# A change to a kernel

A Trainium2 kernel in raw Bass. Each change is traced through the code before it is run; then its result is given, and at the end why.

## The inputs

From the reference program:

~~~python
D_MODEL = 1024
BATCH = 1
SEQ = 1024
DEPTH = 1
CHUNK = 64
EPS = 1e-6
GDN_HEADS = 8
GDN_DK = 64
GDN_DV = 64
CONV_K = 4
GDN_QK = GDN_HEADS * GDN_DK
GDN_V = GDN_HEADS * GDN_DV
GDN_CONV_W = 2 * GDN_QK + GDN_V
FOX_HEADS = 8
FOX_DH = 64
FOX_W = FOX_HEADS * FOX_DH
Q_BLOCK = 128
N_BRANCH = 2
SPLIT_SIZES = (GDN_CONV_W, GDN_V, GDN_HEADS, GDN_HEADS,
               FOX_W, FOX_W, FOX_W, FOX_W, FOX_HEADS,
               N_BRANCH * D_MODEL)
D_IN = sum(SPLIT_SIZES)
kernel_name = "hybrid_gdn_fox_gated_merge"
_drawn_inputs = setup_inputs
def setup_inputs(seed: int = 0) -> dict:
    key = jax.random.key(seed)
    ks = jax.random.split(key, 20)
    f32 = jnp.float32
    nrm = lambda k, shape, scale: jax.random.normal(k, shape, f32) * scale
    gain = lambda k, shape: 1.0 + 0.02 * jax.random.normal(k, shape, f32)
    dt = jnp.exp(jax.random.uniform(ks[5], (DEPTH, GDN_HEADS), f32,
                                    math_log(0.001), math_log(0.1)))
    return {
        'x': jax.random.normal(ks[0], (BATCH, SEQ, D_MODEL), f32),
        'norm_w': gain(ks[1], (DEPTH, D_MODEL)),
        'w_in': nrm(ks[2], (DEPTH, D_MODEL, D_IN), D_MODEL ** -0.5),
        'gate_b': nrm(ks[3], (DEPTH, N_BRANCH * D_MODEL), 0.02),
        'conv_w': nrm(ks[4], (DEPTH, CONV_K, GDN_CONV_W), CONV_K ** -0.5),
        'a_log': jnp.log(jax.random.uniform(ks[6], (DEPTH, GDN_HEADS), f32, 1.0, 16.0)),
        'dt_bias': dt + jnp.log(-jnp.expm1(-dt)),
        'gdn_norm_w': gain(ks[7], (DEPTH, GDN_DV)),
        'f_bias': 2.0 + 0.1 * jax.random.normal(ks[8], (DEPTH, FOX_HEADS), f32),
        'fox_qn_w': gain(ks[9], (DEPTH, FOX_DH)),
        'fox_kn_w': gain(ks[10], (DEPTH, FOX_DH)),
        'fox_on_w': gain(ks[11], (DEPTH, FOX_DH)),
        'w_up_gdn': nrm(ks[12], (DEPTH, GDN_V, D_MODEL), GDN_V ** -0.5),
        'w_up_fox': nrm(ks[13], (DEPTH, FOX_W, D_MODEL), FOX_W ** -0.5),
        'w_out': nrm(ks[14], (DEPTH, D_MODEL, D_MODEL), D_MODEL ** -0.5),
        'final_norm_w': gain(ks[15], (D_MODEL,)),
    }
def setup_inputs(seed=0):
    import zlib
    import numpy as np
    out = dict(_drawn_inputs(seed))
    spreads = {}
    factors = {'norm_w': 3.235,
     'gate_b': 8.0,
     'gdn_norm_w': 8.0,
     'f_bias': 3.153,
     'fox_qn_w': 8.0,
     'fox_kn_w': 8.0,
     'fox_on_w': 8.0,
     'final_norm_w': 2.86}
    for name, (base, spread) in spreads.items():
        noise = np.random.default_rng([zlib.crc32(name.encode()), seed]).standard_normal(out[name].shape)
        drawn = base * np.exp(spread * noise) if base else spread * noise
        out[name] = __import__('jax').numpy.asarray(drawn.astype(out[name].dtype))
    for name, factor in factors.items():
        out[name] = (out[name] * factor).astype(out[name].dtype)
    return out
~~~

## The kernel

This version passes the check below. Parts that the changes do not touch are left out, as marked.

~~~python
import math
from contextlib import ExitStack
import concourse.bass as bass
from concourse import mybir
F32 = mybir.dt.float32
F32R = mybir.dt.float32r
I32 = mybir.dt.int32
ALU = mybir.AluOpType
ACT = mybir.ActivationFunctionType
ds = bass.ds
P = 128
HALF = 512
EPS = 1e-6
NEG = -1e30
LN_MAX = 1e18
DH = 64
C = 64
LN_SCALE = -0.5 * math.log(64.0)
def program(nc, x, norm_w, w_in, gate_b, conv_w, a_log, dt_bias, gdn_norm_w, f_bias,
            fox_qn_w, fox_kn_w, fox_on_w, w_up_gdn, w_up_fox, w_out, final_norm_w, out):
    _, S, D = x.shape
    H = a_log.shape[1]
    KT = D // P
    NT = S // P
    PAIRS = H // 2
    CONV = conv_w.shape[1]
    QKV = conv_w.shape[2]
    HW = H * DH
    COL_Z = QKV
    COL_B = COL_Z + HW
    COL_A = COL_B + H
    COL_FOX = COL_A + H
    COL_F = COL_FOX + 4 * HW
    COL_GATE = COL_F + H
    QKV_T = QKV // P
    N_GDN = QKV_T + PAIRS
    N_FOX = 4 * PAIRS
    assert COL_A == COL_B + H and H == 8
    assert S == 2 * HALF and NT == 8 and KT == 8 and PAIRS == 4 and QKV_T == 12
    w_view = w_in[0].rearrange("(k p) n -> p k n", p=P)
    up_view = [w_up_gdn[0].rearrange("(k p) n -> p k n", p=P), w_up_fox[0].rearrange("(k p) n -> p k n", p=P)]
    rows_dram = nc.dram_tensor("rows_scratch", [3, H, S], F32, kind="Internal").ap()
    y_dram = nc.dram_tensor("y_scratch", [PAIRS * P, S], F32, kind="Internal").ap()
    m_dram = nc.dram_tensor("m_scratch", [D, S], F32, kind="Internal").ap()
    fox_dram = nc.dram_tensor("fox_scratch", [(N_FOX + PAIRS) * P, S], F32, kind="Internal").ap()
    ln_dram = nc.dram_tensor("ln_scratch", [2, H, S], F32, kind="Internal").ap()
    er_dram = nc.dram_tensor("er_scratch", [H, S], F32, kind="Internal").ap()
    fr_dram = nc.dram_tensor("fr_scratch", [PAIRS, 2, 2, S], F32, kind="Internal").ap()
    kk_dram = nc.dram_tensor("kk_scratch", [P, C, C], F32, kind="Internal").ap()
    ee_dram = nc.dram_tensor("ee_scratch", [P, C, C], F32, kind="Internal").ap()
    tt_dram = nc.dram_tensor("tt_scratch", [P, C, C], F32, kind="Internal").ap()
    kk_tile = kk_dram.rearrange("(h t c) j i -> t (c j) h i", h=H, c=2)
    ee_heads = ee_dram.rearrange("(b a x) j i -> b a j x i", b=2, a=PAIRS)
    tt_chunk = tt_dram.rearrange("(b a x) j i -> b x j a i", b=2, a=PAIRS)
    ctx = ExitStack()
    with ctx:
        def sem(name):
            return ctx.enter_context(nc.semaphore(name))
        def sb(name, shape, dt=F32, where=ctx):
            return where.enter_context(nc.sbuf_tensor(name, shape, dt))
        pj = ctx.enter_context(nc.psum_tensor("pj", [P, 2, HALF], F32))
# ... lines 62 to 67 stand in the diff
        w_hi = sb("w_hi", [P, 2, KT, P], F32R)
        w_lo = sb("w_lo", [P, 2, KT, P], F32R)
        ident = sb("ident", [P, P])
        blk_ones = sb("blk_ones", [P, P])
        cst = sb("cst", [P, P])
        vecs = sb("vecs", [P, 16])
        eps_t = vecs[:, 0:1]
# ... lines 75 to 81 stand in the diff
        w_hi_done = sem("w_hi_done")
        w_ready = sem("w_ready")
        pj_done = sem("pj_done")
        pj_free = sem("pj_free")
        SMALL_DMAS = 2
        def load_w(sp, m, col, slot):
            if not (isinstance(m, int) and m < 2):
                sp.wait_ge(w_ready, m - 1)
            sp.dma_start(w_raw[:, slot], w_view[:, :, ds(col, P)]).then_inc(w_loaded[slot], 16)
        def loads_of(m2, slot):
            return 16 * (m2 + 1) + (16 * (SMALL_DMAS - 1) if slot == 0 else 0)
        def split_hi(act, m, m2, slot):
            act.wait_ge(w_loaded[slot], loads_of(m2, slot))
            if not (isinstance(m, int) and m < 2):
                act.wait_ge(pj_done, 2 * (m - 1))
            nc.scalar.activation(w_hi[:, slot], w_raw[:, slot], ACT.Copy).then_inc(w_hi_done, 1)
        def split_lo(dve, m, slot):
            dve.wait_ge(w_hi_done, m + 1)
            nc.vector.tensor_tensor(w_lo[:, slot], w_raw[:, slot], w_hi[:, slot].bitcast(F32),
                                    ALU.subtract).then_inc(w_ready, 1)
        def project(pe, n, slot, half, k, banks=2):
            if k == 0:
                if half == 0:
                    pe.wait_ge(w_ready, n + 1)
                pe.wait_ge(pj_free, 2 * n + half + 3 - banks)
            o = pj[:, half * (banks - 1)]
            cols = slice(HALF * half, HALF * half + HALF)
            nc.tensor.matmul(o, w_hi[:, slot, k], h_hi[:, k, cols], start=(k == 0), stop=False)
            nc.tensor.matmul(o, w_hi[:, slot, k], h_lo[:, k, cols], start=False, stop=False)
            last = nc.tensor.matmul(o, w_lo[:, slot, k], h_hi[:, k, cols], start=False, stop=(k == KT - 1))
            if k == KT - 1:
                last.then_inc(pj_done, 1)
        outer = ctx.enter_context(ExitStack())
        qkv = sb("qkv", [P, QKV_T, S], where=outer)
        zg = sb("zg", [P, PAIRS, S], where=outer)
        st = outer.enter_context(ExitStack())
        big = sb("big", [P, C * C], where=st)
        att = sb("att", [P, C * C], where=st)
        xc = sb("xc", [P, CONV - 1 + S], where=st)
        ebuf = sb("ebuf", [P, S], where=st)
        rows_in = sb("rows_in", [P, P], where=st)
        stat = sb("stat", [P, NT], where=st)
        mq = sb("mq", [P, 4, C], where=st)
        rr = sb("rr", [P, 3, C], where=st)
        tokq = sb("tokq", [P, 3, C], where=st)
        tok3 = sb("tok3", [P, 4, 2 * NT, PAIRS], where=st)
        gl = sb("gl", [P, 2 * NT, PAIRS], where=st)
        glr = sb("glr", [P, 1, C], where=st)
        glv = sb("glv", [P, 1], where=st)
        state = sb("state", [P, 3, PAIRS, DH], where=st)
        qt, kt, vt = (qkv[:, PAIRS * n:PAIRS * (n + 1)] for n in range(3))
        xt, xs = qkv[:, 0:NT], qkv[:, NT:NT + 4]
        nw_row, nw_col = ebuf[0:KT, 0:P], ebuf[:, P:P + KT]
        nw_bc = pc[:, :, :].rearrange("p a s -> p (a s)")
        u_row, e_row, sp_row, keep_row = (big[:, S * n:S * n + S] for n in range(4))
        crow = att[:, 0:S]
        k_sq = zg[:, :, :]
        q_sq = att[:, :].rearrange("p (a s) -> p a s", a=PAIRS)
        kk_st = att[:, :].rearrange("p (a s) -> p a s", a=PAIRS)[:, 2:4]
        lnrow = tmp[:, :]
        fst = xc[:, CONV - 1:].rearrange("p (a s) -> p a s", a=2)
        tm = zg[:, :, :].rearrange("p a (j i) -> p (a j) i", i=C)
        dk = big[:, :].rearrange("p (j i) -> p j i", i=C)
        de = att[:, :].rearrange("p (j i) -> p j i", i=C)
        ktail = big[:, :].rearrange("p (x a d) -> p x a d", x=2 * NT, a=PAIRS)
        at = att[:, :].rearrange("p (x a i) -> p x a i", x=2 * NT, a=PAIRS)
        tinv = tmp[:, :].rearrange("p (n c a i) -> p n c a i", n=2, c=2, a=PAIRS)
        from_keys = mq[:, :, :]
        zeroed = sem("zeroed")
        masks = sem("masks")
        x_loaded = [sem(f"x_loaded{t}") for t in range(NT)]
        nw_step = sem("nw_step")
        rstd_step = sem("rstd_step")
        xs_done = sem("xs_done")
        x_turned = sem("x_turned")
        h_hi_done = sem("h_hi_done")
        h_done = sem("h_done")
        vec_step = sem("vec_step")
        row_act = sem("row_act")
        row_dve = sem("row_dve")
# ... lines 162 to 261 left out
        with nc.Block() as block:
# ... lines 263 to 387 left out
            def _(pool):
# ... lines 389 to 394 left out
                link(nc.gpsimd.memset(ident[:, :], 0.0))
                link(nc.gpsimd.affine_select(ident[:, :], ident[:, :], pattern=[[-1, P]], base=0,
# ... lines 397 to 399 left out
                link(nc.gpsimd.memset(blk_ones[:, :], 0.0))
                link(nc.gpsimd.memset(blk_ones[0:DH, 0:DH], 1.0))
                link(nc.gpsimd.memset(blk_ones[DH:P, DH:P], 1.0))
                link(nc.gpsimd.memset(sel[:, :], 0.0))
                link(nc.gpsimd.memset(sel[0:DH, 0:1], 1.0))
                nc.gpsimd.memset(sel[DH:P, 1:2], 1.0).then_inc(masks, 1)
# ... lines 406 to 649 left out
            def _(dve):
                nc.vector.memset(vecs[:, :], 0.0).then_inc(vec_step, 1)
# ... lines 652 to 704 left out
                nc.vector.tensor_copy(cst[:, :], pa[:, 0, 0:P]).then_inc(vec_step, 1)
# ... lines 706 to 720 left out
                def conv(n):
                    dve.wait_ge(pj_free, 2 * n + 4)
                    y = qkv[:, TILE_M[n]]
                    for d in range(CONV):
                        col = (CONV - 1 - d) * QKV_T + TILE_M[n]
                        tap = cst[:, col:col + 1]
# ... lines 727 to 763 left out
                for n in range(1, N_CONV + 1):
                    conv(n)
                    if n == 7:
                        dve.wait_ge(masks, 2)
                        nc.vector.tensor_tensor(glr[:, 0], ident[:, 0:DH], ident[:, DH:P], ALU.add)
# ... lines 769 to 890 left out
            def _(pe):
                pe.wait_ge(masks, 2)
                def turn_x(t):
                    pe.wait_ge(xs_done, t + 1)
                    for b in range(2):
                        if t >= 2:
                            pe.wait_ge(h_done, 2 * t + b - 1)
                        for k in range(4):
                            last = nc.tensor.transpose(turn_banks[t % 2][:, b, k * P:(k + 1) * P],
                                                       xs[:, t % 4, (4 * b + k) * P:(4 * b + k + 1) * P], ident[:, :])
# ... lines 901 to 917 left out
                nc.tensor.transpose(pj[:, 1, 0:KT], nw_row, ident[0:KT, 0:KT]).then_inc(nw_step, 1)
                pe.wait_ge(nw_step, 18)
                for k in range(KT):
                    last = nc.tensor.transpose(nw_bc[:, P * k:P * k + P], nw_col[:, k:k + 1].broadcast_to((P, P)), ident[:, :])
# ... lines 922 to 951 left out
                nc.tensor.transpose(pa[:, 0, 0:P], rows_in[:, :], ident[:, :]).then_inc(x_turned, 1)
# ... lines 953 to 960 left out
                def head_sums(n, src):
# ... lines 962 to 965 left out
                    for half in range(2):
                        for p in range(PAIRS):
                            last = nc.tensor.matmul(pa[32 * p:32 * p + 32, half], sel[:, :],
# ... lines 969 to 985 left out
                for n in range(2, N_CONV + 1):
# ... lines 987 to 994 left out
                    if n == 11:
                        pe.wait_ge(tokq_done, 5)
                        pe.wait_ge(kk_out, 4)
                        perm = ident[:, :].rearrange("p (b a n) -> p b n a", b=2, a=PAIRS)
# ... lines 999 to 1005 left out
                        last = nc.tensor.matmul(pc[:, 1, 0:C].rearrange("p (n a) -> p a n", a=PAIRS), blk_ones[:, :],
# ... lines 1007 to 1010 left out
                for n in range(N_Z, N_G):
                    project_tile(n)
                    if KQ_AT <= n < KQ_AT + NT:
# ... lines 1014 to 1025 left out
                        for x in (2 * t, 2 * t + 1):
                            for p in (0, 2, 1, 3):
                                for b in range(2):
                                    last = nc.tensor.matmul(pa[half_rows(side(b, p)), p // 2, chunk_cols(2 * (x % 2) + p % 2)],
                                                            kt[half_rows(b), p, chunk_cols(x)], ident[half_rows(b), half_rows(b)],
                                                            start=True, stop=True)
                        last.then_inc(k_turned, 1)
                        for x in (2 * t, 2 * t + 1):
                            for p in range(PAIRS):
                                for b in range(2):
                                    last = nc.tensor.transpose(pc[half_rows(0), b, chunk_cols(PAIRS * (x % 2) + p)],
                                                               vt[half_rows(b), p, chunk_cols(x)], ident[half_rows(b), half_rows(b)])
# ... lines 1038 to 1055 left out
                    else:
                        pe.wait_ge(au_mm, x)
                    for p in range(PAIRS):
                        for b in range(2):
                            keys = nc.tensor.matmul(pb[half_rows(b), 0, chunk_cols(p)], kt[half_rows(b), p, cols],
                                                    now[half_rows(b), p], start=True, stop=True)
                            queries = nc.tensor.matmul(o_banks(t)[half_rows(1 - b), p // 2, chunk_cols(2 * (p % 2) + c)],
                                                       now[half_rows(b), p], qt[half_rows(b), p, cols],
                                                       start=(c == 0 and p % 2 == 0), stop=False, skip_group_check=True)
                    keys.then_inc(ks_mm, 1)
                    queries.then_inc(qs_mm, 1)
                def through(t, c):
                    x = 2 * t + c
                    pe.wait_ge(tt_loaded[t % 2], 64 * (t // 2) + 64)
                    pe.wait_ge(r_step, 2 * x + 2)
                    for p in (0, 2, 1, 3):
                        for b in range(2):
                            last = nc.tensor.matmul(pb[half_rows(side(b, p)), p // 2, U_COL + DH * (p % 2):U_COL + DH * (p % 2) + DH],
                                                    tinv[half_rows(b), t % 2, c, p],
                                                    vt[half_rows(b), p, chunk_cols(x)], start=True, stop=True)
                    last.then_inc(u_mm, 1)
                def from_values(t, c):
                    x = 2 * t + c
                    cols = chunk_cols(x)
                    pe.wait_ge(u_done, x + 1)
                    pe.wait_ge(qs_mm, x + 1)
                    for p in range(PAIRS):
                        for b in range(2):
                            rows = half_rows(side(b, p))
                            states = nc.tensor.matmul(pb[half_rows(b), p // 2, S_COL + DH * (p % 2):S_COL + DH * (p % 2) + DH],
                                                      ktail[rows, x, p], vt[rows, p, cols],
                                                      start=True, stop=True)
                            outs = nc.tensor.matmul(o_banks(t)[half_rows(1 - b), p // 2, chunk_cols(2 * (p % 2) + c)], vt[rows, p, cols],
                                                    at[rows, x, p], start=False, stop=True, skip_group_check=True)
                    states.then_inc(su_mm, 1)
                    outs.then_inc(au_mm, 1)
                def o_sums(t):
                    pe.wait_ge(o_out, 2 * t + 2)
                    nc.tensor.matmul(o_banks(t)[:, 0], blk_ones[:, :], vt[:, :, tok_cols(t)], start=True, stop=True).then_inc(ossq_mm, 1)
                for t in range(NT):
                    fill(1)
                    from_state(t, 0)
                    fill(2)
                    if t:
                        o_sums(t - 1)
                    through(t, 0)
                    fill(1)
                    from_values(t, 0)
                    fill(2)
                    from_state(t, 1)
                    fill(2)
                    through(t, 1)
                    fill(2)
                    from_values(t, 1)
                    fill(2)
                o_sums(NT - 1)
                fill(KT)
                assert done[0] == 2 * (N3 - N_G) * KT + KT
        st.close()
        outer.close()
        fa = sb("fa", [P, KT, S])
        rv = sb("rv", [P, 2, S])
        with ExitStack() as late:
            ohl = sb("ohl", [P, KT, 2, D], F32R, where=late)
            fn_bc = sb("fn_bc", [P, D], where=late)
            fstat = sb("fstat", [P, 2, 3], where=late)
        st = ctx.enter_context(ExitStack())
        mst = sb("mst", [P, HALF], where=st)
        gate = sb("gate", [P, HALF], where=st)
        identr = sb("identr", [P, DH], F32R, where=st)
        maskr = sb("maskr", [P, P], F32R, where=st)
        mask_swap = sb("mask_swap", [P, P], F32R, where=st)
        mcol = sb("mcol", [P, P], where=st)
        ccol = sb("ccol", [P, H * NT], where=st)
        usq = sb("usq", [P, HALF], where=st)
        fk = sb("fk", [P, S], where=st)[:, :]
        fac = sb("fac", [P, HALF], where=st)
        lift = sb("lift", [P, HALF], F32R, where=st)
        up_hi = sb("up_hi", [P, 2, PAIRS, P], F32R, where=st)
        up_lo = sb("up_lo", [P, 2, PAIRS, P], F32R, where=st)
# ... lines 1136 to 1150 stand in the diff
        total = [[fa[:, 4 + n, HALF * b:HALF * b + HALF] for b in range(2)] for n in range(2)]
        merged = fa
        rbc, rbc_k = rv[:, 0], rv[:, 1]
        gate_b1, mst_b1 = fa[:, 5, 0:HALF], fa[:, 6, 0:HALF]
        v_tok = rv[:, 1].rearrange("p (t d) -> p t d", d=P)
        wo_raw = rv
        fq = tmp[:, :]
        q_hi, q_lo, k_hi, k_lo = (qk[:, n] for n in range(4))
        fv = w_raw[:, 1].rearrange("p k n -> p (k n)")
        yb_raw = [fq, fk, rbc, u_buf]
        yb_hi, yb_lo = ya_hi, ya_lo
        score_banks = ((pa[:, 0], pb[:, 0]), (pa[:, 1], pc[:, 0]))
        pv_bank = pc[:, 1]
        side_bank = pb[:, 1]
        xo = w_raw[:, :, :, :].rearrange("p a k n -> p a (k n)")
        m_hi, m_lo = h_hi, h_lo
        banks = (pj, pa, pb, pc)
        up_banks = (pa[:, 0], pa[:, 1], pb[:, 0], pb[:, 1], pc[:, 0], pc[:, 1])
        v_loaded = sem("v_loaded")
        fz_loaded = sem("fz_loaded")
        c_rows = sem("c_rows")
        c_loaded = [sem("c_loaded0"), sem("c_loaded1")]
        const_made = sem("const_made")
        ya_hi_done = sem("ya_hi_done")
        ya_ready = sem("ya_ready")
        up_loaded = sem("up_loaded")
        up_hi_done = sem("up_hi_done")
        up_ready = sem("up_ready")
        up_done = sem("up_done")
        up_free = sem("up_free")
        ngb_done = sem("ngb_done")
        gate_act = sem("gate_act")
        gate_plus = sem("gate_plus")
        m_stored = sem("m_stored")
        fsq_done = sem("fsq_done")
        fsum_mm = sem("fsum_mm")
        frow_act = sem("frow_act")
        frow_stored = sem("frow_stored")
        rq_loaded = sem("rq_loaded")
        rk_loaded = sem("rk_loaded")
        f_normed = sem("f_normed")
        qk_hi = sem("qk_hi")
        qk_lo = sem("qk_lo")
        z_act = sem("z_act")
        z_step = sem("z_step")
        v_turned = sem("v_turned")
        v_out = sem("v_out")
        max_mm = sem("max_mm")
        c_turned = sem("c_turned")
        score_mm = [sem("score_mm0"), sem("score_mm1")]
        m_read = [sem("m_read0"), sem("m_read1")]
        p_exp = [sem("p_exp0"), sem("p_exp1")]
        rt_mm = sem("rt_mm")
        r_made = sem("r_made")
        acc_done = sem("acc_done")
        pv_mm = sem("pv_mm")
        usq_done = sem("usq_done")
        den_mm = sem("den_mm")
        den_sq = sem("den_sq")
        ss_mm = sem("ss_mm")
        t_act = sem("t_act")
        u_step = sem("u_step")
        yb_done = sem("yb_done")
        y_stored = [sem("y_stored0"), sem("y_stored1")]
        yb_loaded = sem("yb_loaded")
        yb_hi_done = sem("yb_hi_done")
        yb_ready = sem("yb_ready")
        ma_loaded = [sem("ma_loaded0"), sem("ma_loaded1")]
        up2_read = sem("up2_read")
        wo_loaded = [sem("wo_loaded0"), sem("wo_loaded1")]
        o_hi_done = sem("o_hi_done")
        o_ready = sem("o_ready")
        m_hi_done = sem("m_hi_done")
        m_ready = sem("m_ready")
        xo_loaded = [sem("xo_loaded0"), sem("xo_loaded1")]
        fn_loaded = sem("fn_loaded")
        out_mm = sem("out_mm")
        sum_done = sem("sum_done")
        LAST_SUMS = (1, 2, 5)
        last_banks = (banks[3][:, 0], banks[3][:, 1, 0:2 * P], banks[0][:, 1, 0:2 * P])
# ... lines 1231 to 1298 left out
        with nc.Block() as block:
# ... lines 1300 to 1433 left out
            def _(act):
# ... lines 1435 to 1469 left out
                def gate_exp(v, psum, dst):
                    act.wait_ge(pj_done, 2 * N3 + v + 1)
                    nc.scalar.activation(dst, psum, ACT.Exp, bias=ngb[:, v // 2:v // 2 + 1], scale=-1.0).then_inc(pj_free, 1)
# ... lines 1473 to 1543 left out
                for hh in range(2):
                    nc.scalar.activation(identr[head_rows(hh), :], ident[head_rows(hh), head_rows(hh)], ACT.Copy)
                    nc.scalar.activation(mask_swap[head_rows(hh), :], mst[head_rows(1 - hh), 0:P], ACT.Copy)
                nc.scalar.activation(maskr[:, :], mst[:, 0:P], ACT.Copy).then_inc(const_made, 2)
                nc.scalar.activation(onesr[:, :], ones[:, :], ACT.Copy).then_inc(const_made, 1)
# ... lines 1549 to 1703 left out
            def _(dve):
                nc.vector.tensor_scalar(ngb[:, :], cst[:, 64:64 + 2 * KT], -1.0, None, ALU.mult).then_inc(ngb_done, 1)
                nc.vector.memset(ones[:, :], 1.0).then_inc(ngb_done, 1)
                nc.vector.memset(mcol[:, :], 0.0).then_inc(ngb_done, 1)
                nc.vector.scalar_tensor_tensor(pick[:, :], ident[:, 0:4], -1.0, ident[:, DH:DH + 4], ALU.mult,
# ... lines 1709 to 1743 left out
                def row_max(p, i):
# ... lines 1745 to 1748 left out
                    for hh in range(2):
# ... lines 1750 to 1760 left out
                        start = 3e38 if first else mpart[:, hh:hh + 1]
                        end = mcol[:, DH * hh + b % 4:DH * hh + b % 4 + 1] if last else mpart[:, hh:hh + 1]
# ... lines 1763 to 1991 left out
            def _(pe):
# ... lines 1993 to 2041 left out
                def head_sums(p):
# ... lines 2043 to 2046 left out
                    for n in range(4):
                        last = nc.tensor.matmul(side_bank[32 * n:32 * n + 32], sel[:, :], src[n // 2][:, half_cols(n % 2)],
# ... lines 2049 to 2073 left out
                def turn_max(p, h):
# ... lines 2075 to 2085 left out
                    nc.tensor.matmul(side_bank[:, 0:P], mcol[:, :], ident[:, :], start=True, stop=True).then_inc(rt_mm, 1)
                def key_scores(p, v):
# ... lines 2088 to 2100 left out
                    for hh in range(2):
                        last = nc.tensor.matmul(bank(u, hh)[:, cols], onesr[head_rows(hh), :].broadcast_to([DH, P]),
# ... lines 2103 to 2144 left out
                def square_sums(p, h):
# ... lines 2146 to 2151 left out
                    nc.tensor.matmul(side_bank, blk_ones[:, :], usq[:, :], start=True, stop=True).then_inc(ss_mm, 1)
                def turn_values(p, h):
# ... lines 2154 to 2161 left out
                    for t in range(4):
                        last = nc.tensor.transpose(side_bank[:, P * t:P * t + P], fv[:, P * (4 * h + t):P * (4 * h + t) + P],
                                                   ident[:, :])
# ... lines 2165 to 2173 left out
                nc.tensor.transpose(side_bank[:, 0:H * NT], mst[0:H * NT, P:2 * P], ident[0:H * NT, 0:H * NT]).then_inc(c_turned, 1)
# ... lines 2175 to 2284 left out
        st.close()
# ... lines 2286 to 2303 left out
~~~

## The check

Each version is built for the chip and then run in the instruction-level simulator with its race detector on. The run must end, and the outputs must be finite and agree with the reference within bounds. A version can fail by a data race, a semaphore race, a deadlock, NaN or inf, wrong values, a read of memory that it has not written, or a refusal by the build. The simulator fills memory that was never written with NaN and refuses most reads of bytes that still belong to an earlier tile.

## Change 1, to the kernel above

~~~diff
--- before.py
+++ after.py
@@ -62,6 +62,7 @@
         pa = ctx.enter_context(nc.psum_tensor("pa", [P, 2, HALF], F32))
         pb = ctx.enter_context(nc.psum_tensor("pb", [P, 2, HALF], F32))
         pc = ctx.enter_context(nc.psum_tensor("pc", [P, 2, HALF], F32))
+        sel = sb("sel", [P, 32])
         h_hi = sb("h_hi", [P, KT, S], F32R)
         h_lo = sb("h_lo", [P, KT, S], F32R)
         w_raw = sb("w_raw", [P, 2, KT, P])
@@ -75,7 +76,8 @@
         gdn_nw = vecs[:, 1:2]
         fox_nw = {"q": vecs[:, 2:3], "k": vecs[:, 3:4], "o": vecs[:, 4:5]}
         sgn, bias_raw, bias_s, alog_raw, coef = (vecs[:, 5 + n:6 + n] for n in range(5))
-        sel = sb("sel", [P, 32])
+        onesr = sb("onesr", [P, 1], F32R)
+        sb("spare", [P, 8])
         tmp = sb("tmp", [P, S])
         consts_loaded = sem("consts_loaded")
         w_loaded = [sem("w_loaded0"), sem("w_loaded1")]
@@ -1136,15 +1138,13 @@
         ya_hi = sb("ya_hi", [P, PAIRS, S], F32R, where=st)
         ya_lo = sb("ya_lo", [P, PAIRS, S], F32R, where=st)
         up_raw = sb("up_raw", [P, PAIRS, P], where=st)
-        mpart = sb("mpart", [P, 2], where=st)
-        onesr = sb("onesr", [P, 1], F32R, where=st)
-        ngb = sb("ngb", [P, 2 * KT], where=st)
         with ExitStack() as own:
             qk = sb("qk", [P, 4, S], F32R, where=own)
         ma = sb("ma", [P, 2, S], where=st)
         gates = sb("gates", [P, 4, HALF], where=st)
         up_side = ma[:, 0, 0:PAIRS * P].rearrange("p (k n) -> p k n", n=P)
         SIDE = 32
+        mpart, ngb = vecs[:, 5:7], cst[:, 0:2 * KT]
         pick, ones = vecs[:, 10:14], vecs[:, 14:15]
         c_all, u_buf, fz = fa[:, 0:2], fa[:, 6], fa[:, 7]
         weight = [[fa[:, 2 + n, HALF * b:HALF * b + HALF] for b in range(2)] for n in range(2)]
~~~

### Trace

1. The diff, hunk by hunk.
 - Hunk 1: `sel` [P,32] (128 bytes per partition) is allocated before `h_hi`.
 - Hunk 2: the old place of `sel` now holds `onesr` [P,1] F32R and an unnamed `spare` [P,8]. Both belong to `ctx`.
 - Hunk 3: `mpart`, `onesr` and `ngb` leave the `st` stack of the second phase. `mpart` becomes `vecs[:, 5:7]` and `ngb` becomes `cst[:, 0:2 * KT]`. No semaphore, wait, PSUM bank or loop changes.

2. Does the first phase still fit? Bytes per partition:
 - `h_hi` and `h_lo` take 65536, the three weight buffers 24576, `ident`, `blk_ones` and `cst` 1536, `vecs` 64, `sel` 128, `tmp` 4096. The sum is 95936.
 - `qkv` adds 49152 and `zg` 16384, giving 161472. `big` and `att` bring 194240.
 - `xc` 4108, `ebuf` 4096, `rows_in` 512, `stat` 32, `mq` 1024, `rr` 768, `tokq` 768, `tok3` 1024, `gl` 256, `glr` 256, `glv` 4 and `state` 3072 bring 210160.
 - The change adds 36 (64 if each tensor is padded to 32), so at most 210224 plus about 50 of older padding. The Trainium skill's SBUF page gives about 208 KiB usable, 212992. It fits on the printed allocations.

3. Does the second phase fit? Before: 95936 + `fa` 32768 + `rv` 8192 = 136896. `st` up to `up_raw` is 59392, the three small tensors 76, and `ma` plus `gates` (or `qk`) 16384, giving 212748. After: 136932 + 59392 + 16384 = 212708, or 212736 with padding. The total falls, so space closes.

4. Moving `ma` and `gates` down 76 bytes (128 with padding) changes what they share with the `late` tensors. Does a new pair overlap?
 - Relative to the end of `rv`: `ohl` 0..65536, `fn_bc` 65536..69632, `fstat` 69632..69656.
 - Before, with padding: `ma` 59520..67712, `gates[:, 0]` 67712..69760. `fstat` lay in `gates[:, 0]`.
 - After: `ma` 59392..67584, `gates[:, 0]` 67584..69632, `gates[:, 1]` from 69632. `fstat` now lies in `gates[:, 1]`.
 - `fstat`'s use is left out. By its name and by `sum_done`, it belongs to the final norm, which follows the output product over the whole merged tensor; the deciding waits are not printed. `ohl` against `ma`, and `fn_bc` against `ma[:, 1]` and `gates[:, 0]`, are the same pairs as before. No failure is shown here, but this remains open.

5. `ngb` in `cst[:, 0:16]`: are live conv taps overwritten? A tap column is `(CONV - 1 - d) * QKV_T + TILE_M[n]`, so 0..47: columns 0..15 are taps. Taps are read by `conv(n)` in the first Block on VectorE. The write, `tensor_scalar(ngb[:, :], cst[:, 64:64 + 2 * KT], ...)`, is the first printed VectorE instruction of the second Block, after every conv. No printed second-Block line reads taps.

6. Does that instruction overlap itself? It writes columns 0..15 and reads 64..79, at distance 64, so the split of a two-port mode meets no shared bytes. The consumer `bias=ngb[:, v // 2:v // 2 + 1]` takes v // 2 within 0..15, a [P,1] SBUF pointer, legal for ScalarE. The increment `ngb_done` is still attached.

7. `mpart` in `vecs[:, 5:7]` covers `sgn` and `bias_raw`. Are they read later? They feed the row gates of the first phase by name; their uses are not printed. `pick` is 10:14 and `ones` 14:15, so neither meets 5:7; `eps_t` and `fox_nw` are 0 and 2..4. In `row_max`, `start = 3e38 if first else mpart[:, hh:hh + 1]` never reads stale content on the first trip; a trip that is not the first reads the previous partial, and the last goes to `mcol`. The chain remains on VectorE with its old waits.

8. `onesr` is written by `activation(onesr[:, :], ones[:, :], ACT.Copy)` with `const_made`, before its reader in `key_scores`. Its dtype stays F32R and its new bytes are private, outside `ohl`. `spare` is never read.

9. `sel`: the three Pool memsets write all 128 partitions of it, and the last increments `masks`. `tmp` may now start 36 bytes further, still a multiple of 4, which satisfies the element-alignment rule on the SBUF page.

10. Weighing: no printed line yields a fault. The riskiest new access is `ngb` over the taps, closed by the conv loop preceding it on VectorE in an earlier Block. The residual doubts are an unseen late use of `sgn` or `bias_raw`, and `fstat` over `gates[:, 1]`. The forecast is a pass.

Verdict before the run: it passes the check (chance of passing: 80 in 100).

### Result

The version passed the check. It also gave the right result on a Trainium2 chip.

## Why change 1 passed

A near version was refused by the build:

~~~text
AssertionError: ran out of SBUF while allocating tensor qk (dt.float32r[128, 4, 1024]); need 16384B, have 16352B (base=212992, top=229344)
  line 2302, in kernel: program(nc, *args)
  line 1144, in program: qk = sb("qk", [P, 4, S], F32R, where=own)
  line 60, in sb: return where.enter_context(nc.sbuf_tensor(name, shape, dt))
~~~

From that version to this one:

~~~diff
--- before.py
+++ after.py
@@ -63,13 +63,5 @@
         pb = ctx.enter_context(nc.psum_tensor("pb", [P, 2, HALF], F32))
         pc = ctx.enter_context(nc.psum_tensor("pc", [P, 2, HALF], F32))
-        ident = sb("ident", [P, P])
-        blk_ones = sb("blk_ones", [P, P])
-        cst = sb("cst", [P, P])
         sel = sb("sel", [P, 32])
-        vecs = sb("vecs", [P, 16])
-        mpart = sb("mpart", [P, 2])
-        onesr = sb("onesr", [P, 1], F32R)
-        ngb = sb("ngb", [P, 2 * KT])
-        sb("spare", [P, 16])
         h_hi = sb("h_hi", [P, KT, S], F32R)
         h_lo = sb("h_lo", [P, KT, S], F32R)
@@ -77,8 +69,14 @@
         w_hi = sb("w_hi", [P, 2, KT, P], F32R)
         w_lo = sb("w_lo", [P, 2, KT, P], F32R)
+        ident = sb("ident", [P, P])
+        blk_ones = sb("blk_ones", [P, P])
+        cst = sb("cst", [P, P])
+        vecs = sb("vecs", [P, 16])
         eps_t = vecs[:, 0:1]
         gdn_nw = vecs[:, 1:2]
         fox_nw = {"q": vecs[:, 2:3], "k": vecs[:, 3:4], "o": vecs[:, 4:5]}
         sgn, bias_raw, bias_s, alog_raw, coef = (vecs[:, 5 + n:6 + n] for n in range(5))
+        onesr = sb("onesr", [P, 1], F32R)
+        sb("spare", [P, 8])
         tmp = sb("tmp", [P, S])
         consts_loaded = sem("consts_loaded")
@@ -1147,4 +1145,5 @@
         up_side = ma[:, 0, 0:PAIRS * P].rearrange("p (k n) -> p k n", n=P)
         SIDE = 32
+        mpart, ngb = vecs[:, 5:7], cst[:, 0:2 * KT]
         pick, ones = vecs[:, 10:14], vecs[:, 14:15]
         c_all, u_buf, fz = fa[:, 0:2], fa[:, 6], fa[:, 7]
~~~

The place closest to breaking is SBUF space when `qk` is allocated, the tightest point printed.

The rule comes from the message. `qk` needs 4 × 1024 × 4 = 16384 bytes, and top − base = 229344 − 212992 = 16352, so the near version is 32 bytes short.

That version kept `mpart` (8 bytes), `onesr` (4), `ngb` (64) and a 64-byte `spare` as separate tensors for the whole kernel. This version keeps only `onesr` and a 32-byte `spare`, and makes the rest views: `mpart, ngb = vecs[:, 5:7], cst[:, 0:2 * KT]`. That is 8 + 64 + 32 = 104 bytes less, or 128 if each tensor is rounded up to 32 bytes. `qk` would then have 16456 to 16480 bytes, which covers 16384 with 72 to 96 spare; the exact base of this version is not printed.

The views must not destroy live data. The conv taps occupy `cst` columns 0 to 47, and `ngb` overwrites 0 to 15 only in the second Block, after `conv(n)` in the first. It reads columns 64 to 79, which are disjoint. `start = 3e38 if first else mpart[:, hh:hh + 1]` keeps the old bytes of `vecs` out of the first maximum.

The trace in hindsight. The forecast was right. Step 3 decided space and step 5 the tap overwrite. Step 3's sums recount: 212748 before, 212708 or 212736 after; "The total falls" against a passing kernel is what carries it. The ceiling of 212992 in step 2 does not: the same padded sum for the near version is 96128 + 40960 + 59392 + 16384 = 212864, under that ceiling, yet the build refused it. What fills the difference is not printed.

Step 4 (`fstat` over `gates[:, 1]`) and step 7 (later readers of `sgn` and `bias_raw`, and the "old waits") rested on left-out lines or names. The pass settles them for the check, and the correct chip result agrees for that run.

To carry over. When small tensors become views of longer-lived ones to make room, compare the bytes live at the tightest later allocation with a version that is known to build, because an absolute sum can miss by more than a hundred bytes (here 128 under the assumed ceiling, yet 32 short). Then check that the last reader of the reused columns comes before the first write through the new name.
